# A change to a kernel

A Trainium2 kernel in Tile for eight cores. Each change is traced through the code before it is run; then its result is given, and at the end why.

## The inputs

From the reference program:

~~~python
D_MODEL = 1024
BATCH = 1
SEQ = 512
DEPTH = 1
HEAD_DIM = 64
HEADS_PER_GROUP = 4
ATTN_PAIRS = ((128, 1), (512, 4), (2048, 16))
N_GROUPS = 3
N_ATTN_HEADS = N_GROUPS * HEADS_PER_GROUP
ATTN_WIDTH = N_ATTN_HEADS * HEAD_DIM
ATTN_OUT_WIDTH = HEADS_PER_GROUP * HEAD_DIM
ATTN_BLOCK = 128
ALIBI_MAX_EXP = 8.0
CONF_WIDTH = 768
CONF_KERNEL = 31
SC_WIDTH = 768
SC_KERNEL = 3
N_BRANCHES = 3
D_FF = 2816
FFN_KERNEL = 3
NORM_EPS = 1e-6
IN_WIDTHS = (ATTN_WIDTH, ATTN_WIDTH, ATTN_WIDTH, CONF_WIDTH, CONF_WIDTH, SC_WIDTH, SC_WIDTH, SC_WIDTH, N_BRANCHES * D_MODEL)
IN_WIDTH = 3 * ATTN_WIDTH + 2 * CONF_WIDTH + 3 * SC_WIDTH + N_BRANCHES * D_MODEL
kernel_name = 'hybrid_dilated_attn_conformer_shortconv_block'
_first_inputs = setup_float32
_narrow_inputs = setup_float32
~~~

The reference program's inputs, by name, type and shape, before any split over the cores:

~~~text
x: bfloat16 [1, 512, 1024]
norm1_g: bfloat16 [1, 1024]
w_in: bfloat16 [1, 1024, 9216]
conf_dw_w: bfloat16 [1, 31, 768]
conf_dw_b: bfloat16 [1, 768]
conf_ln_g: bfloat16 [1, 768]
conf_ln_b: bfloat16 [1, 768]
w_conf_out: bfloat16 [1, 768, 1024]
sc_dw_w: bfloat16 [1, 3, 768]
w_sc_out: bfloat16 [1, 768, 1024]
w_attn_out: bfloat16 [1, 256, 1024]
w_o: bfloat16 [1, 1024, 1024]
norm2_g: bfloat16 [1, 1024]
w_up: bfloat16 [1, 1024, 5632]
ffn_dw_w: bfloat16 [1, 3, 5632]
w_down: bfloat16 [1, 2816, 1024]
final_g: bfloat16 [1024]
~~~

## The kernel

This version passes the check below. Parts that the changes do not touch are left out, as marked.

~~~python
from concourse import mybir, bass
from concourse.libnrt import PhysicalAddress, get_dma_mask_from_physical, logical_to_physical_core_id
from concourse.kernels.custom_comms.mesh import tile_mesh_allgather_device, tile_mesh_alltoall_device
BF = mybir.dt.bfloat16
F32 = mybir.dt.float32
I32 = mybir.dt.int32
ALU = mybir.AluOpType
ACT = mybir.ActivationFunctionType
AX = mybir.AxisListType
G = [list(range(8))]
ALL8 = ("core_a", "core_b", "hbm")
BIG = -1.0e30
EPS = 1e-6
def input_shard_spec():
    return {
        "conf_dw_w": (None, None, ALL8),
        "conf_dw_b": (None, ALL8),
        "sc_dw_w": (None, None, ALL8),
    }
def kernel(tc, ins, outs):
    nc = tc.nc
    pid = nc.partition_id()
    hd = pid // 2
    par = pid % 2
    x, w_in = ins["x"], ins["w_in"]
    with (
        tc.tile_pool(name="wt", bufs=1) as wp,
        tc.tile_pool(name="cst", bufs=1) as cp,
        tc.tile_pool(name="act", bufs=1) as ap,
        tc.tile_pool(name="wk", bufs=2) as wk,
        tc.psum_pool(name="ps", bufs=1) as ps,
        tc.manual_schedule(engines={mybir.EngineType.PE, mybir.EngineType.DVE, mybir.EngineType.Activation}),
    ):
        def mmt(shape=(128, 512), dt=F32):
            return ps.tile(list(shape), dt, name="mm", tag="mm", bufs=4)
        def tpt(shape, dt=BF):
            return ps.tile(list(shape), dt, name="tp", tag="tp", bufs=2)
        def smt(shape, dt=F32):
            return ps.tile(list(shape), dt, name="sm", tag="sm", bufs=2)
        xv = x[0].rearrange("(j r) d -> r j d", r=16)
        xt = []
        sv = cp.tile([51, 96], BF, name="sv")
        g1r = cp.tile([8, 128], BF, name="g1r")
        small = [
            (g1r[:], ins["norm1_g"][0].rearrange("(r c) -> r c", c=128)),
            (sv[0:31], ins["conf_dw_w"][0]),
            (sv[31:34], ins["sc_dw_w"][0]),
            (sv[34:35], ins["conf_dw_b"][:, :]),
            (sv[35:43], ins["conf_ln_g"][0].rearrange("(r c) -> r c", c=96)),
            (sv[43:51], ins["conf_ln_b"][0].rearrange("(r c) -> r c", c=96)),
        ]
        for t in range(4):
            xx = ap.tile([128, 1024], BF, name="xt%d" % t)
            nc.sync.dma_start(out=xx[:], in_=xv[4 * t : 4 * t + 4])
            xt.append(xx)
            if t < 2:
                nc.scalar.dma_start(out=small[t][0], in_=small[t][1])
        for o, i in small[2:]:
            nc.sync.dma_start(out=o, in_=i)
        wq = wp.tile([128, 8, 9, 64], BF, name="wq", offset=0)
        wc = wp.tile([128, 8, 2, 96], BF, name="wc", offset=9216)
        ws = wp.tile([128, 8, 3, 96], BF, name="ws", offset=12288)
        wg = wp.tile([128, 8, 384], BF, name="wg", offset=16896)
        def wcols(dst, col, n):
            nc.sync.dma_start(out=dst, in_=w_in[0, :, bass.ds(col, n)].rearrange("(k p) c -> p k c", p=128))
        for i in (1, 0):
            wcols(wc[:, :, i, :], pid * 96 + (2304 + 768 * i), 96)
        for i in (3, 4, 0, 1, 2, 5, 6, 7, 8):
            wcols(wq[:, :, i, :], hd * 64 + 256 * i, 64)
        for i in (1, 2, 0):
            wcols(ws[:, :, i, :], pid * 96 + (3840 + 768 * i), 96)
        for kh in range(2):
            nc.sync.dma_start(
                out=wg[:, 4 * kh : 4 * kh + 4],
                in_=w_in[0, 512 * kh : 512 * kh + 512, bass.ds(pid * 384 + 6144, 384)].rearrange("(k p) n -> p k n", p=128),
            )
        FCH = [(0, 128), (128, 128), (256, 96)]
        wso = wp.tile([96, 8, 1024], BF, name="wso", offset=31232)
        sov = ins["w_sc_out"][0].rearrange("(r c) n -> c r n", c=96)
        for r in range(0, 8, 2):
            nc.sync.dma_start(out=wso[:, r : r + 2], in_=sov[:, r : r + 2])
        wao = wp.tile([64, 4, 1024], BF, name="wao", offset=23040)
        aov = ins["w_attn_out"][0].rearrange("(h d) n -> d h n", d=64)
        for r in range(0, 4, 2):
            nc.sync.dma_start(out=wao[:, r : r + 2], in_=aov[:, r : r + 2])
        wco = wp.tile([96, 8, 1024], BF, name="wco", offset=47616)
        cov = ins["w_conf_out"][0].rearrange("(r c) n -> c r n", c=96)
        for r in range(0, 8, 2):
            nc.sync.dma_start(out=wco[:, r : r + 2], in_=cov[:, r : r + 2])
        xo = ap.tile([64, 1024], BF, name="xo")
        nc.sync.dma_start(out=xo[:], in_=xv[bass.ds(pid * 2, 2)])
        woo = wp.tile([128, 8, 1024], BF, name="woo", offset=64000)
        oov = ins["w_o"][0].rearrange("(k p) n -> p k n", p=128)
        for r in range(8):
            nc.sync.dma_start(out=woo[:, r], in_=oov[:, r])
        wu = wp.tile([128, 8, 2, 352], BF, name="wu", offset=80384)
        gfb = cp.tile([128, 512], BF, name="gfb")
        sw = cp.tile([34, 128], BF, name="sw")
        nc.gpsimd.memset(sw[:], 0.0)
        wdv = ins["w_down"][0].rearrange("(r c) n -> c r n", c=352)
        wd = [wp.tile([cn, 8, 1024], BF, name="wd%d" % ci, offset=(31232, 47616, 0)[ci]) for ci, (c0, cn) in enumerate(FCH)]
        def load_wd(ci):
            c0, cn = FCH[ci]
            for rr in range(8):
                nc.sync.dma_start(out=wd[ci][:, rr], in_=wdv[c0 : c0 + cn, rr])
        epst = cp.tile([128, 3], F32, name="epst")
        nc.vector.memset(epst[:, 2:3], -64.0)
        nc.vector.memset(epst[:, 0:1], EPS)
        nc.vector.memset(epst[:, 1:2], 4 * EPS)
        tabw = cp.tile([128, 1], F32, name="tabw")
        nc.scalar.activation(tabw[:], epst[:, 0:1], ACT.Sqrt)
        idb = cp.tile([128, 128], BF, name="idb")
        nc.gpsimd.memset(idb[:], 0.0)
        nc.gpsimd.affine_select(out=idb[:], in_=idb[:], compare_op=ALU.not_equal, fill=1.0, base=0, pattern=[[-1, 128]], channel_multiplier=1)
        tqi = cp.tile([128, 1], I32, name="tqi")
        for a in range(4):
            nc.gpsimd.iota(tqi[32 * a : 32 * a + 32, :], pattern=[[0, 1]], base=4 * a, channel_multiplier=16)
        nki = wk.tile([128, 512], I32, name="nki", tag="f2k", bufs=10)
        nc.gpsimd.iota(nki[:], pattern=[[-1, 16], [-16, 32]], base=0, channel_multiplier=0)
        stb = cp.tile([128, 4, 3], F32, name="stb")
# ... lines 121 to 123 left out
        ptb = cp.tile([128, 2], F32, name="ptb")
        nc.gpsimd.memset(ptb[:, 0:1], 0.0)
        nc.gpsimd.memset(ptb[:, 1:2], 1.0)
        nk1i = cp.tile([128, 128], I32, name="nk1i")
        nc.gpsimd.iota(nk1i[:], pattern=[[-4, 4], [-16, 32]], base=0, channel_multiplier=0)
        m2 = cp.tile([128, 128], F32, name="m2")
# ... lines 130 to 132 left out
        onesb = cp.tile([128, 128], BF, name="onesb")
        nc.vector.memset(onesb[:], 1.0)
        warm = cp.tile([128, 512], BF, name="warm")
        nc.vector.memset(warm[:], 0.0)
        X3 = [ap.tile([128, 544], BF, name="X3%d" % c) for c in range(3)]
        for c in range(3):
            nc.vector.memset(X3[c][:], 0.0)
        eA = cp.tile([128, 64], BF, name="eA")
        nc.vector.tensor_tensor(out=eA[:], in0=idb[:, 0:64], in1=idb[:, 64:128], op=ALU.add)
        eB = cp.tile([128, 32], BF, name="eB")
        nc.vector.tensor_tensor(out=eB[:], in0=eA[:, 0:32], in1=eA[:, 32:64], op=ALU.add)
        tq = cp.tile([128, 1], F32, name="tq")
        nc.vector.tensor_copy(out=tq[:], in_=tqi[:])
        nk = wk.tile([128, 512], F32, name="nk", tag="f2k", bufs=10)
        nc.vector.tensor_copy(out=nk[:], in_=nki[:])
        nsl = cp.tile([128, 3], F32, name="nsl")
        nc.vector.tensor_copy(out=nsl[:], in_=stb[:, bass.ds(hd, 1), :].rearrange("p a g -> p (a g)"))
        pv = cp.tile([128, 1], F32, name="pv")
        nc.vector.tensor_copy(out=pv[:], in_=ptb[:, bass.ds(par, 1)])
        tqp = cp.tile([128, 1], F32, name="tqp")
        nc.vector.tensor_tensor(out=tqp[:], in0=tq[:], in1=pv[:], op=ALU.add)
        id2 = cp.tile([64, 64], BF, name="id2")
        nc.vector.tensor_scalar(out=id2[:], in0=idb[0:64, 0:64], scalar1=2.0, scalar2=None, op0=ALU.mult)
        g1T = cp.tile([128, 8], F32, name="g1T")
        B0 = [cp.tile([128, 768], F32, name="B%d" % e) for e in range(2)]
        bms = {}
        def bias_mask(e):
            d = wk.tile([128, 512], F32, name="bd%d" % e, tag="f2k", bufs=10)
            nc.vector.tensor_scalar(out=d[:], in0=nk[:], scalar1=tqp[:], scalar2=2.0 * e, op0=ALU.add, op1=ALU.add)
            mk = wk.tile([128, 512], F32, name="bm%d" % e, tag="f2k", bufs=10)
            nc.gpsimd.tensor_scalar(out=mk[:], in0=d[:], scalar1=-64.0, scalar2=None, op0=ALU.add)
            nc.gpsimd.tensor_tensor(out=mk[:], in0=mk[:], in1=mk[:], op=ALU.mult)
            nc.gpsimd.tensor_scalar(out=mk[:], in0=mk[:], scalar1=4096.0, scalar2=BIG, op0=ALU.is_gt, op1=ALU.mult)
            bms[e] = (d, mk)
        bias_mask(0)
        def bias0(e):
            d, mk = bms[e]
            nc.vector.scalar_tensor_tensor(out=B0[e][:, 0:512], in0=d[:], scalar=nsl[:, 0:1], in1=mk[:], op0=ALU.mult, op1=ALU.add)
        d1 = cp.tile([128, 128], F32, name="d1")
        m1 = cp.tile([128, 128], F32, name="m1")
        def bias12(e):
            if e == 0:
                nc.vector.tensor_copy(out=d1[:], in_=nk1i[:])
                nc.vector.tensor_scalar(out=d1[:], in0=d1[:], scalar1=tq[:], scalar2=None, op0=ALU.add)
                nc.vector.tensor_scalar(out=m1[:], in0=d1[:], scalar1=0.0, scalar2=BIG, op0=ALU.is_lt, op1=ALU.mult)
                nc.vector.tensor_tensor(out=m2[:], in0=m2[:], in1=m1[:], op=ALU.add)
            bias0(e)
            nc.vector.scalar_tensor_tensor(out=B0[e][:, 512:640], in0=d1[:], scalar=nsl[:, 1:2], in1=m1[:], op0=ALU.mult, op1=ALU.add)
            nc.vector.scalar_tensor_tensor(out=B0[e][:, 640:768], in0=d1[:], scalar=nsl[:, 2:3], in1=m2[:], op0=ALU.mult, op1=ALU.add)
        def keep_warm(n):
            o = smt([128, 512])
            for _ in range(n):
                nc.tensor.matmul(o[:], onesb[:], warm[:], start=True, stop=True)
        keep_warm(10)
        tp = tpt([128, 8])
        nc.tensor.transpose(tp[:], g1r[:], idb[0:8, 0:8])
        nc.vector.tensor_copy(out=g1T[:], in_=tp[:])
        svT = cp.tile([96, 51], F32, name="svT")
        cB = cp.tile([128, 3, 8], F32, name="cB")
        nc.gpsimd.memset(cB[:], 0.0)
        dB = cp.tile([128, 3, 8, 32], BF, name="dB")
        hT = ap.tile([128, 8, 512], BF, name="hT", tag="big8")
        hTp = ap.tile([128, 8, 2, 4, 32], BF, name="hTp")
        hv6 = hT[:].rearrange("p k (a e q j) -> p k a e q j", a=4, e=2, q=2)
        g1b = g1T[:].unsqueeze(2).to_broadcast([128, 8, 128])
        tps = []
        pg = mmt([96, 512])
        pa = mmt([96, 512])
        def norm_evac(t):
            tp = tps[t]
            ts = slice(t * 128, t * 128 + 128)
            kd = 8 if t < 2 else 5
            nc.vector.tensor_tensor(out=hT[:, 0:kd, ts], in0=tp[:, 0:kd], in1=g1b[:, 0:kd], op=ALU.mult)
            for k in range(kd, 8):
                nc.scalar.activation(hT[:, k, ts], tp[:, k, :], ACT.Copy, scale=g1T[:, k : k + 1])
            for e in range(2):
                nc.gpsimd.tensor_copy(
                    out=hTp[:, :, e, t, :],
                    in_=hv6[:, :, t, e, bass.ds(par, 1), :].rearrange("p k q j -> p k (q j)"),
                )
        def cproj(t):
            ts = slice(t * 128, t * 128 + 128)
            for o, i in ((pg, 1), (pa, 0)):
                for k in range(8):
                    nc.tensor.matmul(o[:, ts], wc[:, k, i, :], hT[:, k, ts], start=(k == 0), stop=(k == 7))
        def norm_scale(t):
            sq = wk.tile([128, 1024], BF, name="sq", tag="f2k", bufs=10)
            ss = wk.tile([128, 1], F32, name="ss", bufs=4)
            nc.scalar.activation(sq[:], xt[t][:], ACT.Square, accum_out=ss[:])
            rs = wk.tile([128, 1], F32, name="rs", bufs=4)
            nc.scalar.activation(rs[:], ss[:], ACT.Sqrt, scale=1.0 / 1024, bias=epst[:, 0:1])
            nc.vector.reciprocal(rs[:], rs[:])
            xs = wk.tile([128, 1024], BF, name="xs", bufs=3)
            nc.vector.tensor_scalar(out=xs[:], in0=xt[t][:], scalar1=rs[:], scalar2=None, op0=ALU.mult)
            return xs
        def norm_transpose(xs):
            tp = tpt([128, 8, 128])
            tps.append(tp)
            for k in range(8):
                nc.tensor.transpose(tp[:, k, :], xs[:, k * 128 : (k + 1) * 128], idb[:])
        norm_transpose(norm_scale(0))
        norm_transpose(norm_scale(1))
        norm_evac(0)
        norm_transpose(norm_scale(2))
        cproj(0)
        norm_evac(1)
        norm_transpose(norm_scale(3))
        cproj(1)
        norm_evac(2)
        norm_evac(3)
        bias_mask(1)
        cproj(2)
        sp = smt([96, 64], BF)
        nc.tensor.transpose(sp[:, 0:51], sv[:], idb[0:51, 0:51])
        nc.vector.tensor_copy(out=svT[:], in_=sp[:, 0:51])
        for c in range(3):
            for s in range(4):
                n = 8 if s < 3 else 7
                nc.vector.tensor_scalar(
                    out=cB[32 * s : 32 * s + 32, c, 0:n], in0=svT[32 * c : 32 * c + 32, s : s + 4 * n - 3 : 4],
                    scalar1=0.5, scalar2=None, op0=ALU.mult,
                )
        cproj(3)
        nc.vector.tensor_tensor(
            out=dB[:].rearrange("p c m o -> p (c m) o"),
            in0=eB[:].unsqueeze(1).to_broadcast([128, 24, 32]),
            in1=cB[:].rearrange("p c m -> p (c m)").unsqueeze(2).to_broadcast([128, 24, 32]), op=ALU.mult,
        )
        hTp3 = hTp[:].rearrange("p k e a j -> p k (e a j)")
        def proj(w, idx):
            o = mmt([96, 512])
            for k in range(8):
                nc.tensor.matmul(o[:], w[:, k, idx, :], hT[:, k, :], start=(k == 0), stop=(k == 7))
            return o
        th = wk.tile([96, 512], F32, name="th", tag="f2k", bufs=10)
        nc.scalar.activation(th[:], pg[:], ACT.Tanh, scale=0.5)
        for c in range(3):
            cs = slice(32 * c, 32 * c + 32)
            nc.vector.scalar_tensor_tensor(
                out=X3[c][0:32, 30:542].rearrange("p (j r) -> p r j", r=16),
                in0=th[cs].rearrange("p (r j) -> p r j", r=16), scalar=1.0,
                in1=pa[cs].rearrange("p (r j) -> p r j", r=16), op0=ALU.add, op1=ALU.mult,
            )
        for c in range(3):
            for s, cpy in ((1, nc.vector.tensor_copy), (2, nc.vector.tensor_copy), (3, nc.scalar.copy if c == 1 else nc.vector.tensor_copy)):
                cpy(out=X3[c][32 * s : 32 * s + 32, 0:540], in_=X3[c][0:32, s : s + 540])
        bias12(0)
        pk0 = mmt([128, 512])
        pk1 = mmt([128, 512])
        for k in range(8):
            nc.tensor.matmul(pk0[0:64, :], wq[:, k, 3, :], hT[:, k, :], start=(k == 0), stop=(k == 7))
            nc.tensor.matmul(pk1[64:128, 0:256], wq[:, k, 4, :], hTp3[:, k, :], start=(k == 0), stop=(k == 7))
        k0 = ap.tile([64, 512], BF, name="k0")
        nc.scalar.copy(k0[:], pk0[0:64, :])
        k1 = ap.tile([64, 256], BF, name="k1")
        nc.scalar.copy(k1[:], pk1[64:128, 0:256])
        pq = mmt([128, 256])
        for k in range(8):
            nc.tensor.matmul(pq[:], wq[:, k, 0:2, :], hTp3[:, k, :], start=(k == 0), stop=(k == 7))
        q0 = ap.tile([64, 256], BF, name="q0")
        nc.scalar.copy(q0[:], pq[0:64, :])
        q1 = ap.tile([64, 256], BF, name="q1")
        nc.scalar.copy(q1[:], pq[64:128, :])
# ... lines 296 to 299 left out
        q2 = ap.tile([64, 256], BF, name="q2")
        nc.scalar.copy(q2[:], pq2[0:64, :])
        k2 = ap.tile([64, 256], BF, name="k2")
# ... lines 303 to 309 left out
        ysb = ap.tile([96, 8, 64], BF, name="ysb")
# ... lines 311 to 314 left out
        yR = ap.tile([96, 8, 64], BF, name="yR")
        tile_mesh_alltoall_device(tc, yR[:], ysb[:], replica_groups=G)
        pns = []
        def scores(e):
# ... lines 319 to 324 left out
            sb = wk.tile([128, 768], F32, name="sb")
            nc.vector.scalar_tensor_tensor(out=sb[:, 0:512], in0=sA[:], scalar=0.125, in1=B0[e][:, 0:512], op0=ALU.mult, op1=ALU.add)
            nc.vector.scalar_tensor_tensor(out=sb[:, 512:768], in0=sB[:], scalar=0.125, in1=B0[e][:, 512:768], op0=ALU.mult, op1=ALU.add)
            nm = wk.tile([128, 1], F32, name="nm")
            nc.vector.reduce_max(nm[:], sb[:], axis=AX.X, negate=True)
            pr = wk.tile([128, 768], BF, name="pr")
            ls = wk.tile([128, 1], F32, name="ls")
            nc.scalar.activation(pr[:], sb[:], ACT.Exp, bias=nm[:], accum_out=ls[:])
            return pr, ls
        def softnorm(pr, ls):
            rl = wk.tile([128, 1], F32, name="rl")
            nc.vector.reciprocal(rl[:], ls[:])
            pn = wk.tile([128, 768], BF, name="pn")
            nc.vector.tensor_scalar(out=pn[:], in0=pr[:], scalar1=rl[:], scalar2=None, op0=ALU.mult)
            return pn
        oT = ap.tile([64, 8, 32], BF, name="oT")
        oTv = oT[:].rearrange("d (a e) j -> d a e j", e=2)
        def pvmul(e, pn):
            tp = tpt([128, 6, 128])
            for c in range(6):
                nc.tensor.transpose(tp[:, c, :], pn[:, c * 128 : c * 128 + 128], idb[:])
            pT = wk.tile([128, 6, 128], BF, name="pT")
            nc.vector.tensor_copy(out=pT[:], in_=tp[:])
            return pT
        def pvout(e, pT):
            po = smt([64, 128])
            for c in range(6):
                vv = v0[:, c, :] if c < 4 else v12[:, e, (c - 4) * 64 : (c - 4) * 64 + 64]
                nc.tensor.matmul(po[:], vv, pT[:, c, :], start=(c == 0), stop=(c == 5))
            nc.scalar.copy(oTv[:, :, e, :], po[:].rearrange("d (a j) -> d a j", a=4))
        sp0 = scores(0)
        pv0 = mmt([128, 4, 64])
        for c in range(4):
            for k in range(8):
                nc.tensor.matmul(pv0[:, c, :], hT[:, k, c * 128 : c * 128 + 128], wq[:, k, 6, :], start=(k == 0), stop=(k == 7))
        v0 = ap.tile([128, 4, 64], BF, name="v0")
        nc.scalar.copy(v0[:], pv0[:])
        pv1 = mmt([128, 2, 128])
        for e in range(2):
            for k in range(8):
                nc.tensor.matmul(pv1[:, e, :], hTp3[:, k, e * 128 : e * 128 + 128], wq[:, k, 7:9, :], start=(k == 0), stop=(k == 7))
        v12 = ap.tile([128, 2, 128], BF, name="v12")
        nc.scalar.copy(v12[:], pv1[:])
        bias12(1)
        pn0 = softnorm(*sp0)
        sp1 = scores(1)
        pc = proj(ws, 1)
        csb = wk.tile([96, 512], F32, name="csb", tag="f2k", bufs=10)
# ... lines 373 to 381 left out
        yc = wk.tile([96, 8, 64], F32, name="yc", tag="f2k", bufs=10)
# ... lines 383 to 385 left out
        ysq = ap.tile([96, 8, 64], BF, name="ysq")
# ... lines 387 to 389 left out
        oR = ap.tile([64, 8, 32], BF, name="oR")
        sR = ap.tile([96, 8, 64], BF, name="sR")
        gR = ap.tile([128, 8, 3, 64], BF, name="gR")
        sin_ = ap.tile([96, 2 + 512], BF, name="sin_")
# ... lines 394 to 399 left out
        s1 = wk.tile([96, 512], F32, name="s1", tag="f2k", bufs=10)
        s2 = wk.tile([96, 512], F32, name="s2", tag="f2k", bufs=10)
# ... lines 402 to 404 left out
        ssb = ap.tile([96, 8, 64], BF, name="ssb")
# ... lines 406 to 410 left out
        for kh in range(0, 8, 4):
            nc.vector.tensor_copy(out=wu[0:1, kh, :, 0], in_=ssb[0:1, 0, 0:2])
        for kh in range(2):
# ... lines 414 to 418 left out
        for hf in range(2):
# ... lines 420 to 422 left out
        for hv in range(2):
            for ci, (c0, cn) in enumerate(FCH):
                r0 = 16 + (hv * 3 + ci) * 3
                nc.sync.dma_start(out=sw[r0 : r0 + 3, 0:cn], in_=fdw[:, bass.ds(pid * 352 + hv * 2816 + c0, cn)])
        load_wd(2)
        gsb = ap.tile([128, 3, 512], BF, name="gsb")
        def gate(i):
            o = mmt()
            for k in range(8):
                nc.tensor.matmul(o[:], wg[:, k, i * 128 : i * 128 + 128], hT[:, k, :], start=(k == 0), stop=(k == 7))
            nc.scalar.activation(gsb[:, i, :], o[:], ACT.Tanh, scale=0.5)
        pvr = smt([96, 64])
        for r in range(8):
            nc.tensor.matmul(pvr[:], onesb[0:96, 0:96], ysq[:, r, :], start=(r == 0), stop=(r == 7))
        rv = ap.tile([96, 64], F32, name="rv")
        nc.scalar.activation(rv[:], pvr[:], ACT.Sqrt, scale=1.0 / 768, bias=epst[0:96, 0:1])
        nc.vector.reciprocal(rv[:], rv[:])
        gate(0)
        nc.vector.tensor_tensor(out=yc[:], in0=yc[:], in1=rv[:].unsqueeze(1).to_broadcast([96, 8, 64]), op=ALU.mult)
        nc.vector.tensor_tensor(out=yc[:], in0=yc[:], in1=svT[:, 35:43].unsqueeze(2).to_broadcast([96, 8, 64]), op=ALU.mult)
        nc.vector.tensor_tensor(out=yc[:], in0=yc[:], in1=svT[:, 43:51].unsqueeze(2).to_broadcast([96, 8, 64]), op=ALU.add)
        yt = wk.tile([96, 8, 64], F32, name="yt", tag="f2k", bufs=10)
        gate(1)
        nc.scalar.activation(yt[:], yc[:], ACT.Tanh, scale=0.5)
        ya = ap.tile([96, 8, 64], BF, name="ya")
        nc.vector.scalar_tensor_tensor(out=ya[:], in0=yt[:], scalar=1.0, in1=yc[:], op0=ALU.add, op1=ALU.mult)
        gate(2)
        with tc.collective(replica_groups=G, shared_outs=[oR[:], sR[:], gR[:]], sems=3) as cc:
# ... lines 451 to 457 left out
            for i, t in enumerate((oR, sR, gR)):
                cc.wait_inc(cc.sems[i], incs[i], acquire=[t[:]])
        gRv = gR[:].rearrange("p r i t -> p (r i t)").rearrange("p (b f) -> p b f", b=3)
        nc.scalar.activation(tabw[:], epst[:, 0:1], ACT.Sqrt)
# ... lines 462 to 477 left out
        u0 = wk.tile([128, 512], F32, name="u0", tag="f2k", bufs=10)
        u1 = wk.tile([128, 512], F32, name="u1", tag="f2k", bufs=10)
        u2 = wk.tile([128, 512], F32, name="u2", tag="f2k", bufs=10)
        mx = ap.tile([128, 8, 64], BF, name="mx")
        nc.vector.scalar_tensor_tensor(out=u2[:], in0=gRv[:, 2], scalar=1.0, in1=f(bS), op0=ALU.add, op1=ALU.mult)
        nc.vector.scalar_tensor_tensor(out=u0[:], in0=gRv[:, 0], scalar=1.0, in1=f(bA), op0=ALU.add, op1=ALU.mult)
        nc.vector.tensor_tensor(out=u0[:], in0=u0[:], in1=u2[:], op=ALU.add)
        X2 = [mmt([128, 4, 64]), mmt([128, 4, 64])]
        for d in range(8):
            nc.tensor.matmul(X2[d // 4][:, d % 4, :], xo[:, d * 128 : d * 128 + 128], id2[:], start=(d % 4 == 0), stop=False)
        keep_warm(3)
        for hf in range(2):
            hs = slice(256 * hf, 256 * hf + 256)
            nc.vector.scalar_tensor_tensor(out=u1[:, hs], in0=gRv[:, 1, hs], scalar=1.0, in1=f(bC)[:, hs], op0=ALU.add, op1=ALU.mult)
            nc.vector.scalar_tensor_tensor(out=f(mx)[:, hs], in0=u1[:, hs], scalar=0.5, in1=u0[:, hs], op0=ALU.mult, op1=ALU.add)
        swT = cp.tile([128, 34], F32, name="swT")
        tp = tpt([128, 64])
        nc.tensor.transpose(tp[:, 0:34], sw[:], idb[0:34, 0:34])
        nc.vector.tensor_copy(out=swT[:], in_=tp[:, 0:34])
        pairm = cp.tile([128, 128], F32, name="pairm")
        idf = cp.tile([128, 128], F32, name="idf")
        nc.vector.tensor_copy(out=idf[:], in_=idb[:])
        nc.vector.tensor_tensor(out=pairm[:, 0:64], in0=idf[:, 0:64], in1=idf[:, 64:128], op=ALU.add)
        nc.vector.tensor_copy(out=pairm[:, 64:128], in_=pairm[:, 0:64])
        for d in range(8):
            for k in range(4):
                nc.tensor.matmul(X2[d // 4][:, d % 4, :], woo[:, k, d * 128 : d * 128 + 128], mx[:, k, :], start=False, stop=False)
        xsq = ap.tile([128, 8, 64], BF, name="xsq")
        for d in range(8):
            for k in range(4, 8):
                nc.tensor.matmul(X2[d // 4][:, d % 4, :], woo[:, k, d * 128 : d * 128 + 128], mx[:, k, :], start=False, stop=(k == 7 and d % 4 == 3))
            if d % 4 == 3:
                nc.scalar.activation(
                    xsq[:, d - 3 : d + 1].rearrange("p d t -> p (d t)"), f(X2[d // 4]), ACT.Square
                )
        x2b = ap.tile([128, 8, 64], BF, name="x2b")
        pm2 = smt([128, 64])
        for d in range(8):
            nc.tensor.matmul(pm2[:], onesb[:], xsq[:, d, :], start=(d == 0), stop=(d == 7))
        r2 = ap.tile([128, 64], F32, name="r2")
        nc.scalar.activation(r2[:], pm2[:], ACT.Sqrt, scale=1.0 / 1024, bias=epst[:, 1:2])
        nc.vector.reciprocal(r2[:], r2[:])
        h2 = ap.tile([128, 8, 64], BF, name="h2")
        for hf in range(2):
            nc.vector.tensor_tensor(
                out=h2[:, 4 * hf : 4 * hf + 4], in0=X2[hf][:], in1=r2[:].unsqueeze(1).to_broadcast([128, 4, 64]), op=ALU.mult
            )
            nc.scalar.copy(x2b[:, 4 * hf : 4 * hf + 4], X2[hf][:])
        nc.scalar.activation(tabw[:], epst[:, 0:1], ACT.Tanh)
        hR = ap.tile([128, 2, 8, 4, 64], BF, name="hR", tag="big8")
        hRf = [hR[:, i].rearrange("p r d t -> p r (d t)") for i in range(2)]
        with tc.collective(replica_groups=G, shared_outs=hRf, sems=2) as cc:
            incs = [
                cc.remote_dma_broadcast_einops(
                    hRf[i], h2[:, 4 * i : 4 * i + 4].rearrange("p d t -> p (d t)"), remote_sem=cc.sems[i], repeat="R p f -> S p R f"
                )
                for i in range(2)
            ]
            for i in range(2):
                cc.wait_inc(cc.sems[i], incs[i], acquire=[hRf[i]])
        oAll = wp.tile([128, 8, 512], BF, name="oAll", offset=64000)
        nc.vector.memset(oAll[:], 0.0)
        for k in range(8):
            nc.vector.tensor_scalar(
                out=wu[:, k].rearrange("p a b -> p (a b)"), in0=wu[:, k].rearrange("p a b -> p (a b)"),
                scalar1=swT[:, 8 + k : 9 + k], scalar2=None, op0=ALU.mult,
            )
        for i in (0, 1):
            nc.vector.tensor_copy(out=wd[i][0:1, :, 0:1], in_=hR[0:1, 1, :, 0, 0:1])
        load_wd(0)
        load_wd(1)
        keep_warm(12)
        fR = []
        def ffn_mm(ci):
            c0, cn = FCH[ci]
            o = [mmt([cn, 512]), mmt([cn, 512])]
            order = [(hv, k) for k0 in (0, 4) for hv in range(2) for k in range(k0, k0 + 4)] if ci == 0 else [(hv, k) for hv in range(2) for k in range(8)]
            for hv, k in order:
                nc.tensor.matmul(o[hv][:], wu[:, k, hv, c0 : c0 + cn], hR[:, k // 4, :, k % 4, :], start=(k == 0), stop=(k == 7))
            return o
        for ci, (c0, cn) in enumerate(FCH):
            z = []
            o2 = ffn_mm(ci)
            for hv in range(2):
                o = o2[hv]
                up = wk.tile([cn, 2 + 512], BF, name="up%d" % hv)
# ... lines 564 to 568 left out
                t0 = wk.tile([cn, 512], F32, name="t0%d" % hv, tag="f2k", bufs=10)
                t1 = wk.tile([cn, 512], F32, name="t1%d" % hv, tag="f2k", bufs=10)
                zz = wk.tile([cn, 512], F32 if hv == 0 else BF, name="zz%d" % hv, tag="f2k", bufs=10)
# ... lines 572 to 584 left out
                if hv == 1:
                    tg = wk.tile([cn, 512], F32, name="tg", tag="f2k", bufs=10)
                    nc.scalar.activation(tg[:], z[0][:], ACT.Tanh, scale=0.5)
                    tg2 = wk.tile([cn, 512], BF, name="tg2", tag="f2k", bufs=10)
                    nc.vector.scalar_tensor_tensor(out=tg2[:], in0=tg[:], scalar=1.0, in1=z[0][:], op0=ALU.add, op1=ALU.mult)
            fs = ap.tile([cn, 8, 64], BF, name="fs%d" % ci)
            nc.vector.tensor_tensor(out=fs[:].rearrange("p s t -> p (s t)"), in0=tg2[:], in1=z[1][:], op=ALU.mult)
            fr = ap.tile([cn, 8, 64], BF, name="fr%d" % ci)
# ... lines 593 to 595 left out
        F = mmt([128, 512])
        for hf in range(2):
# ... lines 598 to 610 left out
        fsq = ap.tile([128, 512], BF, name="fsq")
        fss = ap.tile([128, 1], F32, name="fss")
# ... lines 613 to 615 left out
        rf = ap.tile([128, 1], F32, name="rf")
        nc.scalar.activation(rf[:], pf[:], ACT.Sqrt, scale=1.0 / 1024, bias=epst[:, 1:2])
        nc.vector.reciprocal(rf[:], rf[:])
        fo = ap.tile([128, 512], BF, name="fo")
        nc.vector.scalar_tensor_tensor(out=fo[:], in0=F[:], scalar=rf[:], in1=gfb[:], op0=ALU.mult, op1=ALU.mult)
        with tc.collective(replica_groups=G, shared_outs=[oAll[:]], sems=1) as cc:
            for arm in tc.SwitchCoreId([mybir.EngineType.Pool], n=128):
# ... lines 623 to 630 left out
                if rank == 0:
                    cc.wait_inc(cc.sems[0], sum(m.bit_count() for m in masks), acquire=[oAll[:]])
        ov = outs[0][0].rearrange("(j r q) (f n) -> f q j r n", r=8, q=2, f=2)
        for hf in range(2):
# ... lines 635 to 638 left out
~~~

## The check

Each version is built for the chip and then run in the instruction-level simulator with its race detector on. The run must end, and the outputs must be finite and agree with the reference within bounds. A version can fail by a data race, a semaphore race, a deadlock, NaN or inf, wrong values, a read of memory that it has not written, or a refusal by the build. The simulator fills memory that was never written with NaN and refuses most reads of bytes that still belong to an earlier tile. Tile gives a tile its slot at its first write; tiles of one tag take their slots in the order in which the code first writes them, while other ready work may be reordered; a deadlock over slots is found when the kernel is built.

## Change 1, to the kernel above

~~~diff
--- before.py
+++ after.py
@@ -38,25 +38,14 @@
         def smt(shape, dt=F32):
             return ps.tile(list(shape), dt, name="sm", tag="sm", bufs=2)
         xv = x[0].rearrange("(j r) d -> r j d", r=16)
-        xt = []
+        xh = ap.tile([128, 512], BF, name="xh")
+        for hf in range(2):
+            (nc.scalar if hf else nc.sync).dma_start(
+                out=xh[64 * hf : 64 * hf + 64], in_=xv[bass.ds(pid * 2, 2), :, 512 * hf : 512 * hf + 512]
+            )
         sv = cp.tile([51, 96], BF, name="sv")
         g1r = cp.tile([8, 128], BF, name="g1r")
-        small = [
-            (g1r[:], ins["norm1_g"][0].rearrange("(r c) -> r c", c=128)),
-            (sv[0:31], ins["conf_dw_w"][0]),
-            (sv[31:34], ins["sc_dw_w"][0]),
-            (sv[34:35], ins["conf_dw_b"][:, :]),
-            (sv[35:43], ins["conf_ln_g"][0].rearrange("(r c) -> r c", c=96)),
-            (sv[43:51], ins["conf_ln_b"][0].rearrange("(r c) -> r c", c=96)),
-        ]
-        for t in range(4):
-            xx = ap.tile([128, 1024], BF, name="xt%d" % t)
-            nc.sync.dma_start(out=xx[:], in_=xv[4 * t : 4 * t + 4])
-            xt.append(xx)
-            if t < 2:
-                nc.scalar.dma_start(out=small[t][0], in_=small[t][1])
-        for o, i in small[2:]:
-            nc.sync.dma_start(out=o, in_=i)
+        nc.sync.dma_start(out=g1r[:], in_=ins["norm1_g"][0].rearrange("(r c) -> r c", c=128))
         wq = wp.tile([128, 8, 9, 64], BF, name="wq", offset=0)
         wc = wp.tile([128, 8, 2, 96], BF, name="wc", offset=9216)
         ws = wp.tile([128, 8, 3, 96], BF, name="ws", offset=12288)
@@ -65,34 +54,21 @@
             nc.sync.dma_start(out=dst, in_=w_in[0, :, bass.ds(col, n)].rearrange("(k p) c -> p k c", p=128))
         for i in (1, 0):
             wcols(wc[:, :, i, :], pid * 96 + (2304 + 768 * i), 96)
-        for i in (3, 4, 0, 1, 2, 5, 6, 7, 8):
+        for o, i in (
+            (sv[0:31], ins["conf_dw_w"][0]),
+            (sv[31:34], ins["sc_dw_w"][0]),
+            (sv[34:35], ins["conf_dw_b"][:, :]),
+            (sv[35:43], ins["conf_ln_g"][0].rearrange("(r c) -> r c", c=96)),
+            (sv[43:51], ins["conf_ln_b"][0].rearrange("(r c) -> r c", c=96)),
+        ):
+            nc.sync.dma_start(out=o, in_=i)
+        for i in (3, 4):
             wcols(wq[:, :, i, :], hd * 64 + 256 * i, 64)
-        for i in (1, 2, 0):
-            wcols(ws[:, :, i, :], pid * 96 + (3840 + 768 * i), 96)
-        for kh in range(2):
-            nc.sync.dma_start(
-                out=wg[:, 4 * kh : 4 * kh + 4],
-                in_=w_in[0, 512 * kh : 512 * kh + 512, bass.ds(pid * 384 + 6144, 384)].rearrange("(k p) n -> p k n", p=128),
-            )
         FCH = [(0, 128), (128, 128), (256, 96)]
         wso = wp.tile([96, 8, 1024], BF, name="wso", offset=31232)
-        sov = ins["w_sc_out"][0].rearrange("(r c) n -> c r n", c=96)
-        for r in range(0, 8, 2):
-            nc.sync.dma_start(out=wso[:, r : r + 2], in_=sov[:, r : r + 2])
         wao = wp.tile([64, 4, 1024], BF, name="wao", offset=23040)
-        aov = ins["w_attn_out"][0].rearrange("(h d) n -> d h n", d=64)
-        for r in range(0, 4, 2):
-            nc.sync.dma_start(out=wao[:, r : r + 2], in_=aov[:, r : r + 2])
         wco = wp.tile([96, 8, 1024], BF, name="wco", offset=47616)
-        cov = ins["w_conf_out"][0].rearrange("(r c) n -> c r n", c=96)
-        for r in range(0, 8, 2):
-            nc.sync.dma_start(out=wco[:, r : r + 2], in_=cov[:, r : r + 2])
-        xo = ap.tile([64, 1024], BF, name="xo")
-        nc.sync.dma_start(out=xo[:], in_=xv[bass.ds(pid * 2, 2)])
         woo = wp.tile([128, 8, 1024], BF, name="woo", offset=64000)
-        oov = ins["w_o"][0].rearrange("(k p) n -> p k n", p=128)
-        for r in range(8):
-            nc.sync.dma_start(out=woo[:, r], in_=oov[:, r])
         wu = wp.tile([128, 8, 2, 352], BF, name="wu", offset=80384)
         gfb = cp.tile([128, 512], BF, name="gfb")
         sw = cp.tile([34, 128], BF, name="sw")
@@ -151,8 +127,13 @@
         nc.vector.tensor_copy(out=pv[:], in_=ptb[:, bass.ds(par, 1)])
         tqp = cp.tile([128, 1], F32, name="tqp")
         nc.vector.tensor_tensor(out=tqp[:], in0=tq[:], in1=pv[:], op=ALU.add)
-        id2 = cp.tile([64, 64], BF, name="id2")
-        nc.vector.tensor_scalar(out=id2[:], in0=idb[0:64, 0:64], scalar1=2.0, scalar2=None, op0=ALU.mult)
+        idf = cp.tile([128, 128], F32, name="idf")
+        nc.vector.tensor_copy(out=idf[:], in_=idb[:])
+        pairm = cp.tile([128, 128], F32, name="pairm")
+        nc.vector.tensor_tensor(out=pairm[:, 0:64], in0=idf[:, 0:64], in1=idf[:, 64:128], op=ALU.add)
+        nc.vector.tensor_copy(out=pairm[:, 64:128], in_=pairm[:, 0:64])
+        id2 = cp.tile([128, 128], BF, name="id2")
+        nc.vector.tensor_scalar(out=id2[:], in0=idb[:], scalar1=2.0, scalar2=None, op0=ALU.mult)
         g1T = cp.tile([128, 8], F32, name="g1T")
         B0 = [cp.tile([128, 768], F32, name="B%d" % e) for e in range(2)]
         bms = {}
@@ -165,6 +146,7 @@
             nc.gpsimd.tensor_scalar(out=mk[:], in0=mk[:], scalar1=4096.0, scalar2=BIG, op0=ALU.is_gt, op1=ALU.mult)
             bms[e] = (d, mk)
         bias_mask(0)
+        bias_mask(1)
         def bias0(e):
             d, mk = bms[e]
             nc.vector.scalar_tensor_tensor(out=B0[e][:, 0:512], in0=d[:], scalar=nsl[:, 0:1], in1=mk[:], op0=ALU.mult, op1=ALU.add)
@@ -183,65 +165,48 @@
             o = smt([128, 512])
             for _ in range(n):
                 nc.tensor.matmul(o[:], onesb[:], warm[:], start=True, stop=True)
-        keep_warm(10)
+        keep_warm(8)
+        sq = wk.tile([128, 512], BF, name="sq", tag="f2k", bufs=10)
+        ss = wk.tile([128, 1], F32, name="ss")
+        nc.scalar.activation(sq[:], xh[:], ACT.Square, accum_out=ss[:])
         tp = tpt([128, 8])
         nc.tensor.transpose(tp[:], g1r[:], idb[0:8, 0:8])
         nc.vector.tensor_copy(out=g1T[:], in_=tp[:])
+        pss = smt([128, 1])
+        nc.tensor.matmul(pss[:], pairm[:], ss[:], start=True, stop=True)
+        rs = wk.tile([128, 1], F32, name="rs")
+        nc.scalar.activation(rs[:], pss[:], ACT.Sqrt, scale=1.0 / 1024, bias=epst[:, 0:1])
+        nc.scalar.activation(tabw[:], epst[:, 0:1], ACT.Tanh)
+        nc.vector.reciprocal(rs[:], rs[:])
+        xs = wk.tile([128, 512], BF, name="xs", bufs=1)
+        nc.vector.tensor_scalar(out=xs[:], in0=xh[:], scalar1=rs[:], scalar2=None, op0=ALU.mult)
+        tp = tpt([128, 4, 2, 64])
+        for c in range(4):
+            nc.tensor.transpose(tp[:, c].rearrange("p h t -> p (h t)"), xs[:, c * 128 : (c + 1) * 128], idb[:])
+        hO = ap.tile([128, 2, 4, 64], BF, name="hO")
+        for hf in range(2):
+            nc.vector.tensor_tensor(
+                out=hO[:, hf], in0=tp[:, :, hf, :], in1=g1T[:, 4 * hf : 4 * hf + 4].unsqueeze(2).to_broadcast([128, 4, 64]), op=ALU.mult
+            )
+        hTs = ap.tile([128, 2, 8, 4, 64], BF, name="hTs", tag="big8")
+        hTf = [hTs[:, i].rearrange("p r d t -> p (r d t)") for i in range(2)]
+        with tc.collective(replica_groups=G, shared_outs=hTf, sems=2) as cc:
+            incs = [
+                cc.remote_dma_broadcast_einops(
+                    hTs[:, i].rearrange("p r d t -> p r (d t)"), hO[:, i].rearrange("p d t -> p (d t)"),
+                    remote_sem=cc.sems[i], repeat="R p f -> S p R f",
+                )
+                for i in range(2)
+            ]
+            for i in range(2):
+                cc.wait_inc(cc.sems[i], incs[i], acquire=[hTf[i]])
+        keep_warm(14)
+        def hTk(k, r0=0, rn=8):
+            return hTs[:, k // 4, r0 : r0 + rn, k % 4, :]
         svT = cp.tile([96, 51], F32, name="svT")
         cB = cp.tile([128, 3, 8], F32, name="cB")
         nc.gpsimd.memset(cB[:], 0.0)
         dB = cp.tile([128, 3, 8, 32], BF, name="dB")
-        hT = ap.tile([128, 8, 512], BF, name="hT", tag="big8")
-        hTp = ap.tile([128, 8, 2, 4, 32], BF, name="hTp")
-        hv6 = hT[:].rearrange("p k (a e q j) -> p k a e q j", a=4, e=2, q=2)
-        g1b = g1T[:].unsqueeze(2).to_broadcast([128, 8, 128])
-        tps = []
-        pg = mmt([96, 512])
-        pa = mmt([96, 512])
-        def norm_evac(t):
-            tp = tps[t]
-            ts = slice(t * 128, t * 128 + 128)
-            kd = 8 if t < 2 else 5
-            nc.vector.tensor_tensor(out=hT[:, 0:kd, ts], in0=tp[:, 0:kd], in1=g1b[:, 0:kd], op=ALU.mult)
-            for k in range(kd, 8):
-                nc.scalar.activation(hT[:, k, ts], tp[:, k, :], ACT.Copy, scale=g1T[:, k : k + 1])
-            for e in range(2):
-                nc.gpsimd.tensor_copy(
-                    out=hTp[:, :, e, t, :],
-                    in_=hv6[:, :, t, e, bass.ds(par, 1), :].rearrange("p k q j -> p k (q j)"),
-                )
-        def cproj(t):
-            ts = slice(t * 128, t * 128 + 128)
-            for o, i in ((pg, 1), (pa, 0)):
-                for k in range(8):
-                    nc.tensor.matmul(o[:, ts], wc[:, k, i, :], hT[:, k, ts], start=(k == 0), stop=(k == 7))
-        def norm_scale(t):
-            sq = wk.tile([128, 1024], BF, name="sq", tag="f2k", bufs=10)
-            ss = wk.tile([128, 1], F32, name="ss", bufs=4)
-            nc.scalar.activation(sq[:], xt[t][:], ACT.Square, accum_out=ss[:])
-            rs = wk.tile([128, 1], F32, name="rs", bufs=4)
-            nc.scalar.activation(rs[:], ss[:], ACT.Sqrt, scale=1.0 / 1024, bias=epst[:, 0:1])
-            nc.vector.reciprocal(rs[:], rs[:])
-            xs = wk.tile([128, 1024], BF, name="xs", bufs=3)
-            nc.vector.tensor_scalar(out=xs[:], in0=xt[t][:], scalar1=rs[:], scalar2=None, op0=ALU.mult)
-            return xs
-        def norm_transpose(xs):
-            tp = tpt([128, 8, 128])
-            tps.append(tp)
-            for k in range(8):
-                nc.tensor.transpose(tp[:, k, :], xs[:, k * 128 : (k + 1) * 128], idb[:])
-        norm_transpose(norm_scale(0))
-        norm_transpose(norm_scale(1))
-        norm_evac(0)
-        norm_transpose(norm_scale(2))
-        cproj(0)
-        norm_evac(1)
-        norm_transpose(norm_scale(3))
-        cproj(1)
-        norm_evac(2)
-        norm_evac(3)
-        bias_mask(1)
-        cproj(2)
         sp = smt([96, 64], BF)
         nc.tensor.transpose(sp[:, 0:51], sv[:], idb[0:51, 0:51])
         nc.vector.tensor_copy(out=svT[:], in_=sp[:, 0:51])
@@ -252,18 +217,58 @@
                     out=cB[32 * s : 32 * s + 32, c, 0:n], in0=svT[32 * c : 32 * c + 32, s : s + 4 * n - 3 : 4],
                     scalar1=0.5, scalar2=None, op0=ALU.mult,
                 )
-        cproj(3)
         nc.vector.tensor_tensor(
             out=dB[:].rearrange("p c m o -> p (c m) o"),
             in0=eB[:].unsqueeze(1).to_broadcast([128, 24, 32]),
             in1=cB[:].rearrange("p c m -> p (c m)").unsqueeze(2).to_broadcast([128, 24, 32]), op=ALU.mult,
         )
+        nc.vector.tensor_copy(out=wq[0:1, 0, 0, 0:1], in_=hTs[0:1, 0, 0, 0, 0:1])
+        for i in (0, 1, 2, 5, 6, 7, 8):
+            wcols(wq[:, :, i, :], hd * 64 + 256 * i, 64)
+        for i in (1, 2, 0):
+            wcols(ws[:, :, i, :], pid * 96 + (3840 + 768 * i), 96)
+        for kh in range(2):
+            nc.sync.dma_start(
+                out=wg[:, 4 * kh : 4 * kh + 4],
+                in_=w_in[0, 512 * kh : 512 * kh + 512, bass.ds(pid * 384 + 6144, 384)].rearrange("(k p) n -> p k n", p=128),
+            )
+        sov = ins["w_sc_out"][0].rearrange("(r c) n -> c r n", c=96)
+        for r in range(0, 8, 2):
+            nc.sync.dma_start(out=wso[:, r : r + 2], in_=sov[:, r : r + 2])
+        aov = ins["w_attn_out"][0].rearrange("(h d) n -> d h n", d=64)
+        for r in range(0, 4, 2):
+            nc.sync.dma_start(out=wao[:, r : r + 2], in_=aov[:, r : r + 2])
+        cov = ins["w_conf_out"][0].rearrange("(r c) n -> c r n", c=96)
+        for r in range(0, 8, 2):
+            nc.sync.dma_start(out=wco[:, r : r + 2], in_=cov[:, r : r + 2])
+        oov = ins["w_o"][0].rearrange("(k p) n -> p k n", p=128)
+        for r in range(8):
+            nc.sync.dma_start(out=woo[:, r], in_=oov[:, r])
+        hTp = ap.tile([128, 8, 2, 4, 32], BF, name="hTp")
+        for i in range(2):
+            for e in range(2):
+                nc.vector.tensor_copy(
+                    out=hTp[:, 4 * i : 4 * i + 4, e].rearrange("p k a j -> p a k j"),
+                    in_=hTs[:, i].rearrange("p (a e) k t -> p a e k t", e=2)[:, :, e, :, bass.ds(par * 32, 32)],
+                )
+        hT = ap.tile([128, 8, 8, 64], BF, name="hT")
+        for i in range(2):
+            for rh in range(2):
+                nc.gpsimd.tensor_copy(
+                    out=hT[:, 4 * i : 4 * i + 4, 4 * rh : 4 * rh + 4], in_=hTs[:, i, 4 * rh : 4 * rh + 4].rearrange("p r k t -> p k r t")
+                )
         hTp3 = hTp[:].rearrange("p k e a j -> p k (e a j)")
         def proj(w, idx):
             o = mmt([96, 512])
             for k in range(8):
-                nc.tensor.matmul(o[:], w[:, k, idx, :], hT[:, k, :], start=(k == 0), stop=(k == 7))
+                nc.tensor.matmul(o[:], w[:, k, idx, :], hTk(k), start=(k == 0), stop=(k == 7))
             return o
+        pg = mmt([96, 512])
+        pa = mmt([96, 512])
+        for k0 in (0, 4):
+            for o, i in ((pg, 1), (pa, 0)):
+                for k in range(k0, k0 + 4):
+                    nc.tensor.matmul(o[:], wc[:, k, i, :], hTk(k), start=(k == 0), stop=(k == 7))
         th = wk.tile([96, 512], F32, name="th", tag="f2k", bufs=10)
         nc.scalar.activation(th[:], pg[:], ACT.Tanh, scale=0.5)
         for c in range(3):
@@ -280,7 +285,7 @@
         pk0 = mmt([128, 512])
         pk1 = mmt([128, 512])
         for k in range(8):
-            nc.tensor.matmul(pk0[0:64, :], wq[:, k, 3, :], hT[:, k, :], start=(k == 0), stop=(k == 7))
+            nc.tensor.matmul(pk0[0:64, :], wq[:, k, 3, :], hTk(k), start=(k == 0), stop=(k == 7))
             nc.tensor.matmul(pk1[64:128, 0:256], wq[:, k, 4, :], hTp3[:, k, :], start=(k == 0), stop=(k == 7))
         k0 = ap.tile([64, 512], BF, name="k0")
         nc.scalar.copy(k0[:], pk0[0:64, :])
@@ -356,7 +361,7 @@
         pv0 = mmt([128, 4, 64])
         for c in range(4):
             for k in range(8):
-                nc.tensor.matmul(pv0[:, c, :], hT[:, k, c * 128 : c * 128 + 128], wq[:, k, 6, :], start=(k == 0), stop=(k == 7))
+                nc.tensor.matmul(pv0[:, c, :], hT[:, k, 2 * c : 2 * c + 2, :].rearrange("p r t -> p (r t)"), wq[:, k, 6, :], start=(k == 0), stop=(k == 7))
         v0 = ap.tile([128, 4, 64], BF, name="v0")
         nc.scalar.copy(v0[:], pv0[:])
         pv1 = mmt([128, 2, 128])
@@ -429,7 +434,7 @@
         def gate(i):
             o = mmt()
             for k in range(8):
-                nc.tensor.matmul(o[:], wg[:, k, i * 128 : i * 128 + 128], hT[:, k, :], start=(k == 0), stop=(k == 7))
+                nc.tensor.matmul(o[:], wg[:, k, i * 128 : i * 128 + 128], hTk(k), start=(k == 0), stop=(k == 7))
             nc.scalar.activation(gsb[:, i, :], o[:], ACT.Tanh, scale=0.5)
         pvr = smt([96, 64])
         for r in range(8):
@@ -484,7 +489,10 @@
         nc.vector.tensor_tensor(out=u0[:], in0=u0[:], in1=u2[:], op=ALU.add)
         X2 = [mmt([128, 4, 64]), mmt([128, 4, 64])]
         for d in range(8):
-            nc.tensor.matmul(X2[d // 4][:, d % 4, :], xo[:, d * 128 : d * 128 + 128], id2[:], start=(d % 4 == 0), stop=False)
+            hf = d // 4
+            nc.tensor.matmul(
+                X2[hf][:, d % 4, :], xh[:, d % 4 * 128 : d % 4 * 128 + 128], id2[:, 64 * hf : 64 * hf + 64], start=(d % 4 == 0), stop=False
+            )
         keep_warm(3)
         for hf in range(2):
             hs = slice(256 * hf, 256 * hf + 256)
@@ -494,11 +502,6 @@
         tp = tpt([128, 64])
         nc.tensor.transpose(tp[:, 0:34], sw[:], idb[0:34, 0:34])
         nc.vector.tensor_copy(out=swT[:], in_=tp[:, 0:34])
-        pairm = cp.tile([128, 128], F32, name="pairm")
-        idf = cp.tile([128, 128], F32, name="idf")
-        nc.vector.tensor_copy(out=idf[:], in_=idb[:])
-        nc.vector.tensor_tensor(out=pairm[:, 0:64], in0=idf[:, 0:64], in1=idf[:, 64:128], op=ALU.add)
-        nc.vector.tensor_copy(out=pairm[:, 64:128], in_=pairm[:, 0:64])
         for d in range(8):
             for k in range(4):
                 nc.tensor.matmul(X2[d // 4][:, d % 4, :], woo[:, k, d * 128 : d * 128 + 128], mx[:, k, :], start=False, stop=False)
~~~

### Trace

1. Hunks in order.
 - Loads: four `xt%d` tiles give way to `xh` [128,512]. `g1r` loads on sync; `sv` loads move after `wc`. Only `wq` columns 3 and 4 load early, and `xo` goes.
 - `idf`, `pairm` move up; `id2` grows to [128,128].
 - `bias_mask(1)` moves up (tag f2k).
 - Norm: `ss`, `pss` (tag sm), `rs`, `xs`, `tp` [128,4,2,64] (tag tp), `hO`, and `hTs` (tag big8), filled by a new collective with two semaphores.
 - Old `norm_*` and `cproj` are removed.
 - A one-element `wq` copy gates the remaining load of `wq` index 0; `hTp` and `hT` are built from `hTs`.
 - `proj`, `pg/pa`, `pk0`, `gate` read `hTk`; `pv0` reads the 4-D `hT`.
 - The X2 residual uses `xh` and the larger `id2`.

2. Does `xh` hold the right rows? `xv` is [16,32,1024]. Each half takes two residues by 32 tokens, so partition 64*hf + t holds token t, features 512*hf onward. The two DMAs write partitions 0-63 and 64-127, covering every byte.

3. Is the row statistic complete? `pairm[p,m]` is 1 where p equals m modulo 64, because columns 64:128 copy 0:64. Thus `pss[m]` adds the sums of both halves. Both operands are fp32, and `pss` takes one fp32 column in a bank. `pairm` is written before this use.

4. Do the transposes give the right features? For c=0, `tp[:,0]` receives 128 columns (h,t); for c=3, features 384-511 of each half. `hO[p,hf,c,t]` is multiplied by `g1T[:,4*hf+c]`, which is feature block k=4*hf+c. The tile is 4*2*64*2 = 1024 bytes, within one 2 KiB bank, and its dtype is that of `xs`. Product and scale agree.

5. PSUM tags and order. The tag totals stay mm 4, tp 2, sm 2, eight banks. Through `sm` pass the first warm tile, `pss`, the second warm tile, `sp`; each has its last access before a later one needs its slot. In `mm` come `pg`, `pa`, `pk0`, `pk1`: four slots, then `pq` takes one that `pg` or `pa` frees, after `th` and the X3 writes. No cycle arises.

6. Could f2k run short? Even if none were released up to `th`: `nki`, `nk`, `bd0`, `bm0`, `bd1`, `bm1`, `sq`, `th`, eight of ten. `bias12(0)` frees two before the later tiles, and `bias12(1)` precedes `csb`. The tag is not exhausted here.

7. Space. `hT` adds 8192 bytes beside big8; `xh`, `hO` add 2048 and `id2` 128. Removed are 8192 for `xt`, 2048 for `xo`, and 3*2048-1024 = 5120 for `xs`. The sum shrinks.

8. The collective's operands. The destination is `hTs[:, i].rearrange("p r d t -> p r (d t)")`, shape [128,8,256], three dims. The source is [128,256]. The pattern is `repeat="R p f -> S p R f"`: per receiver S, the target is named with three axes, p, R and f. The other call with this very pattern passes `hRf[i]`, which is `"p r d t -> p r (d t)"`, shape [128,8,256], so p=128, R=8, f=256 each have a dim.

9. Can this form be matched? The source fixes p=128 and f=256; with 8 ranks the target needs R=8 as its own axis. The new target has 128, 8 and 256. As printed, "p R f" does not name a two-dim operand, and the target is not one. Bytes agree (8*256*2 = 4096 per half), with rank r at 256*r. The pattern's own axes fit the operand. The helper's checks are not printed, so a shape refusal stays open.

10. Slot reuse across cores. `hR` takes the big8 slot after `hTs`. The last `hTs` readers are `gate(2)` matmuls and the two copy groups. Peers write `hR` only through the collective, which declares it in `shared_outs`; the local release covers those readers, in the same place where the old `hT` had `gate(2)` as its last reader. No new unordered access appears.

11. `hTp` indices. For i=1, e=1, the input picks ranks 1,3,5,7 (r=2a+e), blocks k=4..7, tokens par*32 onward; old residue 4a+2e+q with q=par is rank 2a+e, half q. Shapes on both sides are [128,4,4,32]. Correct.

12. `hT` on gpsimd touches SBUF only, four copies of [128,4,4,64] covering k 0-7 and ranks 0-7. In `pv0` c=3 reads ranks 6,7, a 128-token run. `hTk` gives [128,8,64], 512 columns in the rank order that equals the former column order.

13. The gate copy writes `wq[0:1,0,0,0:1]` from `hTs`, after which the DMA for i=0 overwrites it; tracked WAW orders this. All seven remaining indices plus 3, 4 make nine, so no `wq` byte read later is unfilled. `wso`, `wao`, `wco`, `woo` loads follow before their uses.

14. X2: for d=5, hf=1, `xh[:,128:256]` against `id2[:,64:128]` picks partitions 64-127, features 640-767, times 2. The contraction spans 128 rows, with the other half multiplied by zero. The start flags are unchanged, one per bank, and cleared bits make the later columns overwrite.

15. Removed waits and left-out lines: the `norm_*` blocks held only tracked dependencies. Lines 296-314 and parts of `scores` are not printed, so no claim is made on them.

16. Weighing: arithmetic, slots and ordering close. What stays open is how the helper checks the collective's target under a pattern of three axes per receiver, where the sibling call too keeps R separate. If the helper refuses the operand, the build stops before any simulation; if it accepts it, the layout is right and the kernel passes. The forecast is a refusal by the build, with a pass as the alternative.

Verdict before the run: the build refuses it (chance of passing: 42 in 100).

### Result

The version passed the check.

## Why change 1 passed

A near version was refused by the build:

~~~text
AssertionError: matmul: the stationary operand (lhsT) lowers to [[4096, 128], [256, 2], [1, 64]], which must be a [K, M] pattern with exactly one free dimension (got 3 dims including the partition dim); slice or rearrange lhsT so its free dims merge (the compiler back end: "RHS AP can only have one free dimension")
~~~

From that version to this one (the hunks that bear on the fault; one other is left out):

~~~diff
--- before.py
+++ after.py
@@ -252,4 +252,10 @@
                     in_=hTs[:, i].rearrange("p (a e) k t -> p a e k t", e=2)[:, :, e, :, bass.ds(par * 32, 32)],
                 )
+        hT = ap.tile([128, 8, 8, 64], BF, name="hT")
+        for i in range(2):
+            for rh in range(2):
+                nc.gpsimd.tensor_copy(
+                    out=hT[:, 4 * i : 4 * i + 4, 4 * rh : 4 * rh + 4], in_=hTs[:, i, 4 * rh : 4 * rh + 4].rearrange("p r k t -> p k r t")
+                )
         hTp3 = hTp[:].rearrange("p k e a j -> p k (e a j)")
         def proj(w, idx):
@@ -356,5 +362,5 @@
         for c in range(4):
             for k in range(8):
-                nc.tensor.matmul(pv0[:, c, :], hTk(k, 2 * c, 2), wq[:, k, 6, :], start=(k == 0), stop=(k == 7))
+                nc.tensor.matmul(pv0[:, c, :], hT[:, k, 2 * c : 2 * c + 2, :].rearrange("p r t -> p (r t)"), wq[:, k, 6, :], start=(k == 0), stop=(k == 7))
         v0 = ap.tile([128, 4, 64], BF, name="v0")
         nc.scalar.copy(v0[:], pv0[:])
~~~

The weakest place is the stationary operand of the `pv0` matmuls. `hTs` is laid out [128, 2, 8, 4, 64] so that each half arrives whole, so two ranks of one feature block lie 4*64 = 256 elements apart. The near version passed `hTk(k, 2 * c, 2)`, which lowers to the message's `[[4096, 128], [256, 2], [1, 64]]`: two free dims that cannot merge.

The deciding rule comes from the message: lhsT must be a [K, M] pattern with exactly one free dimension.

Here `hT = ap.tile([128, 8, 8, 64], ...)` puts the ranks of a block 64 elements apart. `hT[:, k, 2 * c : 2 * c + 2, :].rearrange("p r t -> p (r t)")` is therefore one run of 128 elements. The four `nc.gpsimd.tensor_copy` calls each fill 4 by 4 of the 64 (k, rank) blocks, so every byte is written. They read `hTs` only after the count declared with `acquire=[hTf[i]]`, and Tile tracks their writes before `pv0` reads `hT`.

The other uses of `hTk(k)` are moving operands of shape [128, 8, 64], and those built in the passing version.

On a chip. No chip run of this version is shown, and a pass in the simulator leaves that open.

The trace in hindsight. Step 9's suspicion of a shape refusal went wrong; the shapes and axes that step 8 lists are right. "As printed, "p R f" does not name a two-dim operand" is no objection: the target has p=128, R=8 and f=256, each its own dim. Steps 8 and 9 had themselves found what favours a pass: three dims, with rank r at 256*r, the same form as the 3-D `hRf[i]`. Step 16 still made the refusal the forecast, resting it on unknown behaviour of the helper. The run shows that the three-dim target is accepted.

The place that mattered was passed quickly. Step 12 says "In `pv0` c=3 reads ranks 6,7, a 128-token run", which is true of `hT`, but it does not ask why `hT` exists beside `hTs` or compare the 256-element rank step with the 64-element one. The separate copy and the `(r t)` rearrange in the printed code point to that.

To carry over. When a change gives a gathered activation a new layout, check each matmul that uses it as lhsT: its free dims must merge into one free dim, even where the same view was accepted as the moving operand.
